# A change to a kernel

A Trainium2 kernel in Tile for eight cores. Each change is traced through the code before it is run; then its result is given, and at the end why.

## The inputs

From the reference program:

~~~python
D_MODEL = 1024
BATCH = 1
SEQ = 2048
DEPTH = 1
CHUNK = 64
Q_BLOCK = 128
EPS = 1e-6
FOX_HEADS = 8
FOX_HD = 64
FOX_W = FOX_HEADS * FOX_HD
MLA_HEADS = 8
MLA_NOPE = 64
MLA_ROPE = 32
MLA_V = 64
Q_LORA = 256
KV_LORA = 128
ROPE_THETA = 10000.0
MLA_W = MLA_HEADS * MLA_V
MIX_W = FOX_W + MLA_W
IN_SIZES = (FOX_W, FOX_W, FOX_W, FOX_HEADS, Q_LORA, KV_LORA, MLA_ROPE)
IN_COLS = int(sum(IN_SIZES))
IN_SPLITS = [int(s) for s in np.cumsum(IN_SIZES)[:-1]]
D_FF = 4 * D_MODEL
kernel_name = "hymba_fox_mla_sqrelu_block"
_drawn_inputs = setup_float32
def setup_float32(seed: int = 0) -> dict:
    key = jax.random.key(0)
    ks = jax.random.split(key, 16)
    L = DEPTH
    def w(k, shape, fan_in):
        return jax.random.normal(k, shape, jnp.float32) * fan_in ** -0.5
    def gain(k, shape):
        return 1.0 + 0.05 * jax.random.normal(k, shape, jnp.float32)
    return {
        "x": jax.random.normal(ks[0], (BATCH, SEQ, D_MODEL), jnp.float32),
        "g_mix": gain(ks[1], (L, D_MODEL)),
        "w_in": w(ks[2], (L, D_MODEL, IN_COLS), D_MODEL),
        "b_f": 3.0 + 0.5 * jax.random.normal(ks[3], (L, FOX_HEADS), jnp.float32),
        "g_q": gain(ks[4], (L, Q_LORA)),
        "w_q_up": w(ks[5], (L, Q_LORA, MLA_HEADS * (MLA_NOPE + MLA_ROPE)), Q_LORA),
        "g_kv": gain(ks[6], (L, KV_LORA)),
        "w_kv_up": w(ks[7], (L, KV_LORA, MLA_HEADS * (MLA_NOPE + MLA_V)), KV_LORA),
        "w_o": w(ks[8], (L, MIX_W, D_MODEL), MIX_W),
        "g_mlp": gain(ks[9], (L, D_MODEL)),
        "w_ff1": w(ks[10], (L, D_MODEL, D_FF), D_MODEL),
        "w_ff2": w(ks[11], (L, D_FF, D_MODEL), D_FF),
        "g_final": gain(ks[12], (D_MODEL,)),
    }
def setup_float32(seed=0):
    import zlib
    import numpy as np
    out = dict(_drawn_inputs(seed))
    spreads = {}
    factors = {'g_mix': 2.825, 'g_q': 8.0, 'g_kv': 8.0, 'g_mlp': 4.827}
    for name, (base, spread) in spreads.items():
        noise = np.random.default_rng([zlib.crc32(name.encode()), seed]).standard_normal(out[name].shape)
        drawn = base * np.exp(spread * noise) if base else spread * noise
        out[name] = __import__('jax').numpy.asarray(drawn.astype(out[name].dtype))
    for name, factor in factors.items():
        out[name] = (out[name] * factor).astype(out[name].dtype)
    return out
def setup_inputs():
    return {k: jnp.asarray(v).astype(jnp.bfloat16) for k, v in setup_float32(0).items()}
~~~

## The kernel

This version passes the check below.

~~~python
from contextlib import ExitStack
import numpy as np
import concourse.bass as bass
from concourse import mybir
from concourse.replica_groups import get_cc_xor_peer_info
F32 = mybir.dt.float32
F16 = mybir.dt.float16
BF = mybir.dt.bfloat16
ALU = mybir.AluOpType
ACT = mybir.ActivationFunctionType
AX = mybir.AxisListType
SAFE = 1e-30
GROUPS = [list(range(8))]
def input_shard_spec():
    return {}
def _consts():
    pos = np.arange(2048, dtype=np.float32)
    inv = (np.float32(10000.0) ** (-np.arange(16, dtype=np.float32) / np.float32(16))).astype(np.float32)
    ang = (pos[:, None] * inv[None, :]).astype(np.float32)
    cos, sin = np.cos(ang).astype(np.float32), np.sin(ang).astype(np.float32)
    c32 = np.concatenate([cos, cos], axis=1).T
    s32 = np.concatenate([sin, sin], axis=1).T
    csT = np.stack([np.tile(c32, (4, 1)), np.tile(s32, (4, 1))], axis=1).reshape(128, 4096)
    csR = np.concatenate([cos, cos, -sin, sin], axis=1).copy()
    ident = np.eye(128, dtype=np.float32)
    q = np.arange(128)[:, None]
    k = np.arange(128)[None, :]
    mf = np.where(k > q, -1e30, 0.0).astype(np.float32)
    mm = np.where((k // 64) > (q // 64), -1e30, 0.0).astype(np.float32)
    big = np.concatenate([ident, mf, mm], axis=1)
    a = np.arange(16) % 2 * 8 + np.arange(16) // 2
    U = (a[:, None] < a[None, :]).astype(np.float32)
    augf = np.zeros((33, 8, 2, 2, 128), np.float32)
    augf[0, :, 0], augf[1, :, 0] = -64.0, -1.0
    augf[2, :, 1], augf[3, :, 1] = 64.0, 1.0
    augf[32, :, 1] = -1.0
    augm = np.zeros((2, 8, 2, 2, 128), np.float32)
    augm[0, :, 1] = -1.0
    augm[1, :, 0, :, 0:64] = 1.0
    augm[1, :, 1, :, 64:128] = -60000.0
    augf, augm = (a.transpose(0, 2, 1, 3, 4) for a in (augf, augm))
    return csT, csR, big, U, augf.reshape(33, 4096), augm.reshape(2, 4096)
def kernel(tc, ins, outs):
    nc = tc.nc
    out = outs[0]
    csT, csR, big_np, U_np, augf_np, augm_np = _consts()
    with ExitStack() as es:
        def sb(name, bufs=1, **kw):
            return es.enter_context(tc.sbuf_pool(name=name, bufs=bufs, **kw))
        main = sb("main")
        qkp = tc.sbuf_pool(name="qk", bufs=1, side="right")
        qk = qkp.__enter__()
        ps = {
            n: es.enter_context(tc.psum_pool(name=f"ps_{n}", bufs=k)) for n, k in (("s", 2), ("g", 2), ("a", 2), ("m", 1), ("f", 1))
        }
        PE, POOL, DVE, ACTE = (getattr(mybir.EngineType, n) for n in ("PE", "Pool", "DVE", "Activation"))
        def pt(n, shape=(128, 512), dt=F32):
            return ps[n].tile(list(shape), dt, name=n)
        turn = [0]
        def pany():
            turn[0] += 1
            return pt("sga"[turn[0] % 3])
        qkf = qk.tile([128, 2, 8, 2, 128], F16, name="QKF")
        qkm = qk.tile([128, 2, 8, 2, 128], F16, name="QKM")
        QKF, QKM = (a[:].rearrange("p w r t i -> p r w t i") for a in (qkf, qkm))
        VALL = qk.tile([128, 8, 2, 2, 65], F16, name="VALL")
        FALL = main.tile([16, 128], F32, name="FALL")
        OTA = main.tile([128, 8, 128], F16, name="OTA")
        OTB = main.tile([128, 8, 128], F16, name="OTB")
        OT = [OTA, OTB]
        YA = nc.dram_tensor("ya", [8, 128, 1024], BF)
        ccs = ExitStack()
        cc = ccs.enter_context(
            tc.collective(
                replica_groups=GROUPS,
                sems=9,
                shared_outs=[qkf[0:64], qkm[0:96], VALL[:], FALL[:], OTA[:], OTB[:], YA[:, :, :]],
            )
        )
        def after(ins, dep):
            if dep is not None:
                tc.add_manual_dep(
                    ins.ins, dep.ins.name,
                    mybir.DependencyInfo(mybir.DependencyClass.Sync, mybir.DependencyReason.DATA), reason="paced load",
                )
        d_big = nc.inline_tensor(big_np.astype(mybir.dt.np(BF)), name="cbig")
        d_U = nc.inline_tensor(U_np, name="cU")
        d_csT = nc.inline_tensor(csT, name="ccsT")
        d_csR = nc.inline_tensor(csR, name="ccsR")
        d_augf = nc.inline_tensor(augf_np.astype(np.float16), name="caugf")
        d_augm = nc.inline_tensor(augm_np.astype(np.float16), name="caugm")
        p1 = tc.sbuf_pool(name="p1", bufs=1, side="right")
        p1c = p1.__enter__()
        bigc = main.tile([128, 384], BF, name="bigc")
        win = p1c.tile([128, 8, 1960], BF, name="win")
        win_d = ins["w_in"][0].rearrange("(k p) c -> p k c", p=128)
        xs = [main.tile([128, 1024], BF, name=f"x{t}") for t in range(2)]
        gall = p1c.tile([19, 128], BF, name="gall")
        warm = p1c.tile([128, 512], BF, name="warm")
        nc.vector.memset(warm[:], 0.0)
        nc.vector.memset(qkf[96:128], 0.0)
        nc.vector.memset(qkm[96:128], 0.0)
        pid = nc.scalar.partition_id()
        for t in range(2):
            nc.scalar.dma_start(out=xs[t][:], in_=ins["x"][0, bass.ds(pid * 128 + t * 1024, 128), :])
        nc.sync.dma_start(out=bigc[:], in_=d_big[:, :])
        nc.sync.dma_start(out=gall[0:8], in_=ins["g_mix"][0].rearrange("(k p) -> k p", p=128))
        nc.sync.dma_start(out=gall[8:10], in_=ins["g_q"][0].rearrange("(k p) -> k p", p=128))
        nc.sync.dma_start(out=gall[10:11], in_=ins["g_kv"][0].rearrange("(k p) -> k p", p=128))
        nc.sync.dma_start(out=gall[11:19], in_=ins["g_mlp"][0].rearrange("(k p) -> k p", p=128))
        nc.sync.dma_start(out=win[:, :, 1536:1960], in_=win_d[:, :, 1536:1960])
        csr = p1c.tile([128, 2, 64], F32, name="csr")
        cst = p1c.tile([128, 2, 2, 128], F32, name="cst")
        bf_ = main.tile([8, 1], F32, name="bf")
        bfh = main.tile([8, 1], BF, name="bfh")
        U = p1c.tile([16, 16], F32, name="U")
        gfin = main.tile([128, 1024], BF, name="gfin")
        pid_g = nc.gpsimd.partition_id()
        nc.gpsimd.dma_start(out=csr[:], in_=d_csR[:, :].rearrange("(t r) c -> r t c", t=2)[bass.ds(pid_g * 128, 128), :, :])
        nc.sync.dma_start(out=bfh[:], in_=ins["b_f"][0].rearrange("(k p) -> k p", p=1))
        for lo in (0, 256, 512, 768):
            nc.sync.dma_start(out=win[:, :, lo:lo + 256], in_=win_d[:, :, lo:lo + 256])
        nc.gpsimd.dma_start(
            out=cst[:].rearrange("p w t i -> p (w t) i"),
            in_=d_csT[:, :].rearrange("c (w r) -> c w r", w=4)[:, :, bass.ds(pid_g * 128, 128)],
        )
        wqr = p1c.tile([128, 2, 8, 96], BF, name="wqr")
        wkr = p1c.tile([128, 8, 2, 64], BF, name="wkr")
        wqn = p1c.tile([128, 2, 512], BF, name="wqn")
        wqp = p1c.tile([128, 2, 2, 256], BF, name="wqp")
        wkv = p1c.tile([128, 2, 8, 64], BF, name="wkv")
        nc.sync.dma_start(
            out=wqr[:].rearrange("p k h c -> p k (h c)"), in_=ins["w_q_up"][0].rearrange("(k p) c -> p k c", p=128)
        )
        nc.sync.dma_start(out=wkr[:].rearrange("p h w d -> p (h w d)"), in_=ins["w_kv_up"][0])
        nc.sync.dma_start(out=U[:], in_=d_U[:, :])
        nc.sync.dma_start(out=qkf[64:97].rearrange("p w r t i -> p (w r t i)"), in_=d_augf[:, :])
        for n, row in enumerate((96, 127)):
            nc.sync.dma_start(out=qkm[row:row + 1].rearrange("p w r t i -> p (w r t i)"), in_=d_augm[n:n + 1, :])
        nc.sync.dma_start(out=win[:, :, 1024:1536], in_=win_d[:, :, 1024:1536])
        idb = bigc[:, 0:128]
        maskf = bigc[:, 128:256]
        maskm = bigc[:, 256:384]
        id16 = main.tile([128, 128], F16, name="id16")
        gT = main.tile([128, 19], F32, name="gT")
        gm, glat, gml = gT[:, 0:8], gT[:, 8:11], gT[:, 11:19]
        mhalf = main.tile([128, 2], F32, name="mhalf")
        one = main.tile([128, 1], F16, name="one")
        ones16 = p1c.tile([16, 128], F32, name="ones16")
        sV = p1c.tile([128, 8, 2, 2, 65], F16, name="sV")
        wA = sb("wA")
        wo = wA.tile([128, 8, 1024], BF, name="wo")
        W1 = [wA.tile([128, 8, 1024], BF, name=f"W1_{c}") for c in range(3)]
        junk = p1c.tile([128, 1024], BF, name="junk")
        def rms(ss, n):
            r = main.tile([128, n], F32, name="rstd", bufs=4)
            nc.gpsimd.tensor_scalar(out=r[:], in0=ss[:], scalar1=1e-6, scalar2=None, op0=ALU.add)
            nc.gpsimd.tensor_tensor(out=r[:], in0=r[:], in1=mhalf[:, 0:n], op=ALU.pow)
            return r
        front = ExitStack()
        front.enter_context(tc.manual_schedule(engines={PE, POOL, DVE, ACTE}))
        wp = pt("a")
        for i in range(10):
            nc.tensor.matmul(wp[:], warm[:, 0:128], warm[:], start=True, stop=True)
        nc.gpsimd.memset(mhalf[:], -0.5)
        nc.gpsimd.memset(ones16[:], 1.0)
        nc.gpsimd.memset(one[:], 1.0)
        nc.gpsimd.memset(sV[:, :, :, :, 64:65], 1.0)
        nc.vector.tensor_copy(id16[:], idb)
        nc.scalar.preload_act_table_set("natural_log_exp_and_others")
        hT = p1c.tile([128, 8, 2, 128], F16, name="hT")
        gp = pt("m", (128, 19), BF)
        nc.tensor.transpose(gp[:], gall[:], bigc[0:19, 0:19])
        for i in range(2):
            nc.tensor.matmul(wp[:], warm[:, 0:128], warm[:], start=True, stop=True)
        for t in range(2):
            ss = main.tile([128, 1], F32, name="ss", bufs=4)
            nc.scalar.activation(junk[:], xs[t][:], ACT.Square, scale=1.0 / 32, accum_out=ss[:])
            r = rms(ss, 1)
            dr = p1c.tile([128, 128], F16, name="dr", bufs=2)
            nc.vector.tensor_scalar(out=dr[:], in0=idb, scalar1=r[:, 0:1], scalar2=None, op0=ALU.mult)
            if t == 0:
                nc.vector.tensor_copy(gT[:], gp[:])
            for e in range(2):
                tp = pt("sg"[e], (128, 4, 128))
                for k in range(4):
                    nc.tensor.matmul(
                        tp[:, k, :], xs[t][:, (e * 4 + k) * 128:(e * 4 + k + 1) * 128], dr[:], start=True, stop=True
                    )
                nc.vector.tensor_tensor(
                    out=hT[:, e * 4:e * 4 + 4, t, :], in0=tp[:],
                    in1=gm[:, e * 4:e * 4 + 4].unsqueeze(2).to_broadcast([128, 4, 128]), op=ALU.mult,
                )
        def hTk(k):
            return hT[:, k].rearrange("p t i -> p (t i)")
        latT = p1c.tile([128, 3, 2, 128], F16, name="latT")
        krT = p1c.tile([128, 2, 128], F16, name="krT")
        z = p1c.tile([8, 256], F32, name="z")
        lns = []
        def latents(t):
            pl = pt("a")
            for k in range(8):
                nc.tensor.matmul(pl[:, 0:424], hT[:, k, t, :], win[:, k, 1536:1960], start=(k == 0), stop=(k == 7))
            ss = main.tile([128, 2], F32, name="ss2", bufs=2)
            nc.scalar.activation(junk[:, 0:256], pl[:, 8:264], ACT.Square, scale=1.0 / 16, accum_out=ss[:, 0:1])
            nc.scalar.activation(
                junk[:, 256:384], pl[:, 264:392], ACT.Square, scale=float(128 ** -0.5), accum_out=ss[:, 1:2]
            )
            r = rms(ss, 2)
            ln = p1c.tile([128, 424], F16, name="ln", bufs=2)
            t1 = p1c.tile([128, 32], F32, name="t1", bufs=2)
            t2 = p1c.tile([128, 32], F32, name="t2", bufs=2)
            nc.vector.tensor_copy(ln[:, 416:424], pl[:, 0:8])
            nc.vector.tensor_tensor(out=t1[:], in0=pl[:, 392:424], in1=csr[:, t, 0:32], op=ALU.mult)
            nc.vector.tensor_tensor(out=t2[:, 0:16], in0=pl[:, 408:424], in1=csr[:, t, 32:48], op=ALU.mult)
            nc.vector.tensor_tensor(out=t2[:, 16:32], in0=pl[:, 392:408], in1=csr[:, t, 48:64], op=ALU.mult)
            nc.vector.tensor_tensor(out=ln[:, 384:416], in0=t1[:], in1=t2[:], op=ALU.add)
            nc.vector.tensor_scalar(out=ln[:, 0:256], in0=pl[:, 8:264], scalar1=r[:, 0:1], scalar2=None, op0=ALU.mult)
            nc.vector.tensor_scalar(out=ln[:, 256:384], in0=pl[:, 264:392], scalar1=r[:, 1:2], scalar2=None, op0=ALU.mult)
            lns.append(ln)
        def latents_T(t):
            ln = lns[t]
            tp = pt("f", (128, 4, 128), F16)
            nc.tensor.transpose(tp[0:40, 3, :], ln[:, 384:424], id16[:])
            for k in range(3):
                nc.tensor.transpose(tp[:, k, :], ln[:, k * 128:(k + 1) * 128], id16[:])
            nc.vector.tensor_scalar(
                out=z[:, t * 128:(t + 1) * 128], in0=tp[32:40, 3, :], scalar1=bf_[:, 0:1], scalar2=None, op0=ALU.add
            )
            nc.vector.tensor_copy(krT[64:96, t, :], tp[0:32, 3, :])
            nc.vector.tensor_tensor(
                out=latT[:, :, t, :], in0=tp[:, 0:3, :], in1=glat.unsqueeze(2).to_broadcast([128, 3, 128]), op=ALU.mult
            )
        def latk(k):
            return latT[:, k].rearrange("p t i -> p (t i)")
        sF = p1c.tile([64, 8, 512], F16, name="sF")
        def foxqk(w, cp):
            pq = pany()
            for j in range(2):
                lo = w * 512 + (cp * 2 + j) * 128
                for k in range(8):
                    nc.tensor.matmul(
                        pq[:, j * 256:(j + 1) * 256], win[:, k, lo:lo + 128], hTk(k), start=(k == 0), stop=(k == 7)
                    )
            pv = pq[:].rearrange("p (j f) -> p j f", j=2)
            dst = sF[:, cp * 4:cp * 4 + 4, w * 256:(w + 1) * 256].rearrange("p (j e) f -> p j e f", e=2)
            nc.scalar.copy(dst[:, :, 0, :], pv[0:64])
            nc.vector.tensor_copy(dst[:, :, 1, :], pv[64:128])
        def send_qk(dst, rows, src, w, sem):
            inc = cc.remote_dma_broadcast_einops(
                dst[0:rows, w].rearrange("p r t i -> p r (t i)"), src[0:rows, :, w * 256:(w + 1) * 256],
                remote_sem=cc.sems[sem], rearrange="R p S f -> S p R f",
            )
            cc.wait_inc(cc.sems[sem], inc, acquire=[dst[0:rows, w]])
        def tok(b):
            return b % 8, b // 8
        SC = (0.125, float(96 ** -0.5))
        order = [(hd, b) for hd in range(2) for b in range(8)]
        order += [(0, 8), (0, 9), (1, 8), (0, 10), (1, 9), (0, 11), (1, 10), (0, 12), (1, 11), (0, 13), (1, 12), (0, 14),
                  (0, 15), (1, 13), (1, 14), (1, 15)]
        m16s, mxs, PTs, avs, o_sb = {}, {}, {}, {}, {}
        def s_unit(i, c, redo=False):
            hd, b = order[i]
            QK = QKF if hd == 0 else QKM
            K = 128 if hd == 0 else 127
            R, t = tok(b)
            q = QK[0:K, R, 0, t, :]
            nch = b // 4 + 1
            if c == 0:
                m16s[i] = main.tile([128, 1], F16, name="m16r" if redo else "m16", bufs=2 if redo else 8)
                if nch > 1:
                    mxs[i] = main.tile([128, 4], F32, name="mxr" if redo else "mx", bufs=2 if redo else 8)
            n = min(4, b + 1 - c * 4)
            Rc, tc_ = tok(c * 4)
            s = pt("s")
            last = c == nch - 1
            if hd == 0:
                nc.tensor.matmul(
                    s[:, 0:n * 128], q, QK[0:K, Rc:Rc + n, 1, tc_, :], start=True, stop=not last, skip_group_check=True
                )
                if last:
                    nc.tensor.matmul(
                        s[:, (n - 1) * 128:n * 128], idb, maskf, start=False, stop=True, skip_group_check=True
                    )
            else:
                m = n - 1 if last else n
                if m:
                    nc.tensor.matmul(s[:, 0:m * 128], q, QK[0:K, Rc:Rc + m, 1, tc_, :], start=True, stop=True)
                if last:
                    nc.tensor.matmul(
                        s[:, m * 128:n * 128], QK[:, R, 0, t, :], QK[:, R, 1, t, :], start=True, stop=True
                    )
            dst = m16s[i][:, 0:1] if nch == 1 else mxs[i][:, c:c + 1]
            nc.vector.tensor_reduce(out=dst, in_=s[:, 0:n * 128], axis=AX.X, op=ALU.max)
            if last and nch > 1:
                nc.vector.tensor_reduce(out=m16s[i][:, 0:1], in_=mxs[i][:, 0:nch], axis=AX.X, op=ALU.max)
        near = {}
        def near_scores(b0):
            m = near[b0] = main.tile([128, 4], F16, name="near", bufs=2)
            for e in range(2):
                s = pt("s")
                for j in range(2):
                    b = b0 + e * 2 + j
                    R, t = tok(b)
                    q = QKF[:, R, 0, t, :]
                    Rp, tp = tok(max(b - 1, 0))
                    for n, (Rk, tk, diag) in enumerate(((Rp, tp, b == 0), (R, t, True))):
                        o = s[:, j * 256 + n * 128:j * 256 + n * 128 + 128]
                        nc.tensor.matmul(o, q, QKF[:, Rk, 1, tk, :], start=True, stop=not diag, skip_group_check=True)
                        if diag:
                            nc.tensor.matmul(o, idb, maskf, start=False, stop=True, skip_group_check=True)
                nc.vector.tensor_reduce(
                    out=m[:, e * 2:e * 2 + 2], in_=s[:].rearrange("p (j k) -> p j k", j=2), axis=AX.X, op=ALU.max
                )
        def near_rows(b0):
            R0, t = tok(b0)
            tp = pt("m", (1, 4, 128), F16)
            for j in range(4):
                nc.tensor.transpose(tp[:, j, :], near[b0][:, j:j + 1], id16[:])
            nc.vector.tensor_copy(QKF[96:97, R0:R0 + 4, 0, t, :], tp[:])
        units = [(i, g) for i, (hd, b) in enumerate(order) for g in range(b // 4 + 1)]
        first = {}
        for u, (i, g) in enumerate(units):
            first.setdefault(i, u)
        latents(0)
        latents(1)
        nc.vector.tensor_copy(bf_[:], bfh[:])
        foxqk(0, 0)
        latents_T(0)
        for k in range(2):
            pr = wqp[:, k].rearrange("p w (h c) -> p w h c", c=32)
            nc.vector.tensor_copy(pr[:, 0], wqr[:, k, :, 64:96])
            nc.vector.tensor_scalar(
                out=pr[:, 1, :, 0:16], in0=wqr[:, k, :, 80:96], scalar1=-1.0, scalar2=None, op0=ALU.mult
            )
            nc.vector.tensor_copy(pr[:, 1, :, 16:32], wqr[:, k, :, 64:80])
        foxqk(0, 1)
        latents_T(1)
        az = p1c.tile([8, 256], F32, name="az")
        lf = p1c.tile([8, 256], F32, name="lf")
        nc.vector.scalar_tensor_tensor(out=az[:], in0=z[:], scalar=-1.0, in1=z[:], op0=ALU.mult, op1=ALU.max)
        nc.scalar.activation(az[:], az[:], ACT.Exp, scale=-1.0)
        nc.scalar.activation(az[:], az[:], ACT.Ln, bias=1.0)
        nc.vector.scalar_tensor_tensor(out=lf[:], in0=z[:], scalar=0.0, in1=az[:], op0=ALU.min, op1=ALU.subtract)
        nc.gpsimd.tensor_copy(wkv[:, 1], wkr[:, :, 1])
        for k in range(2):
            nc.gpsimd.tensor_copy(wqn[:, k].rearrange("p (h c) -> p h c", c=64), wqr[:, k, :, 0:64])
        nc.gpsimd.tensor_copy(wkv[:, 0], wkr[:, :, 0])
        inc = cc.remote_dma_broadcast_einops(
            FALL[:], lf[:], remote_sem=cc.sems[0], rearrange="R S (t i) -> S (R t) i", sizes={"t": 2}
        )
        cc.wait_inc(cc.sems[0], inc, acquire=[FALL[:]])
        sM = p1c.tile([128, 8, 512], F16, name="sM")
        nc.gpsimd.tensor_copy(
            sM[64:96, :, 256:512], krT[64:96].rearrange("p t i -> p (t i)").unsqueeze(1).to_broadcast([32, 8, 256])
        )
        send_qk(qkf, 64, sF, 0, 1)
        foxqk(1, 0)
        foxqk(1, 1)
        send_qk(qkf, 64, sF, 1, 7)
        cs = p1c.tile([16, 128], F32, name="cs")
        def cum():
            nc.vector.tensor_tensor_scan(
                out=cs[:], data0=ones16[:], data1=FALL[:], initial=0.0, op0=ALU.mult, op1=ALU.add
            )
        def forget_rows():
            po = pt("m", (128, 1))
            nc.tensor.matmul(po[0:16, :], U[:], cs[:, 127:128], start=True, stop=True)
            off = main.tile([16, 1], F32, name="off")
            nc.vector.tensor_copy(off[:], po[0:16, :])
            nc.vector.tensor_scalar(out=cs[:], in0=cs[:], scalar1=off[:, 0:1], scalar2=8.0, op0=ALU.add, op1=ALU.mult)
            cp_ = p1c.tile([64, 128], F16, name="cp")
            nc.vector.tensor_scalar(out=cp_[0:16], in0=cs[:], scalar1=1.0 / 64, scalar2=None, op0=ALU.mult)
            nc.vector.scalar_tensor_tensor(
                out=cp_[32:48], in0=cp_[0:16], scalar=-64.0, in1=cs[:], op0=ALU.mult, op1=ALU.add
            )
            for row, side, w, q in ((64, 1, 0, nc.sync), (66, 0, 0, nc.scalar), (65, 1, 1, nc.sync), (67, 0, 1, nc.scalar)):
                q.dma_start(
                    out=qkf[row:row + 1, side].rearrange("p r t i -> p (r t) i"), in_=cp_[w * 32:w * 32 + 16, :]
                )
        def rope_mm(c):
            pq = pany()
            for w in range(2):
                for k in range(2):
                    nc.tensor.matmul(
                        pq[:, w * 256:(w + 1) * 256], wqp[:, k, w, c * 128:(c + 1) * 128], latk(k),
                        start=(k == 0), stop=(k == 1),
                    )
            return pq
        def rope_out(c, pq):
            tab = p1c.tile([128, 2, 256], F32, name="tab", bufs=2)
            nc.vector.tensor_tensor(
                out=tab[:], in0=pq[:].rearrange("p (w f) -> p w f", w=2), in1=cst[:].rearrange("p w t i -> p w (t i)"),
                op=ALU.mult,
            )
            qr = p1c.tile([128, 256], F16, name="qr", bufs=2)
            nc.vector.tensor_tensor(out=qr[:], in0=tab[:, 0], in1=tab[:, 1], op=ALU.add)
            for j in range(4):
                nc.vector.tensor_copy(sM[64:96, c * 4 + j, 0:256], qr[j * 32:(j + 1) * 32])
        def nope_mm(src, cp):
            pk = pany()
            for j in range(2):
                c = cp * 2 + j
                o = pk[:, j * 256:(j + 1) * 256]
                if src == 0:
                    for k in range(2):
                        nc.tensor.matmul(o, wqn[:, k, c * 128:(c + 1) * 128], latk(k), start=(k == 0), stop=(k == 1))
                else:
                    wk = wkv[:, 0, c * 2:c * 2 + 2].rearrange("p h d -> p (h d)")
                    nc.tensor.matmul(o, wk, latk(2), start=True, stop=True)
            return pk
        def nope_out(src, cp, pk):
            pv = pk[:].rearrange("p (j f) -> p j f", j=2)
            dst = sM[0:64, cp * 4:cp * 4 + 4, src * 256:(src + 1) * 256].rearrange("p (j e) f -> p j e f", e=2)
            nc.scalar.copy(dst[:, :, 0, :], pv[0:64])
            if src == 0:
                nc.scalar.copy(dst[:, :, 1, :], pv[64:128])
            else:
                nc.vector.tensor_copy(dst[:, :, 1, :], pv[64:128])
        def v_fox(t):
            pv = pany()
            for k in range(8):
                nc.tensor.matmul(pv[:], hT[:, k, t, :], win[:, k, 1024:1536], start=(k == 0), stop=(k == 7))
            nc.scalar.copy(sV[:, :, 0, t, 0:64], pv[:].rearrange("p (h d) -> p h d", d=64))
        def v_mla(t):
            pv = pany()
            nc.tensor.matmul(pv[:], latT[:, 2, t, :], wkv[:, 1].rearrange("p h d -> p (h d)"), start=True, stop=True)
            nc.scalar.copy(sV[:, :, 1, t, 0:64], pv[:].rearrange("p (h d) -> p h d", d=64))
        v_fox(0)
        cum()
        v_mla(0)
        forget_rows()
        pr = [rope_mm(c) for c in range(2)]
        rope_out(0, pr[0])
        v_fox(1)
        v_mla(1)
        inc = cc.remote_dma_broadcast_einops(
            VALL[:].rearrange("p r w t i -> p r (w t i)"),
            sV[:].rearrange("p r w t i -> p r (w t i)"),
            remote_sem=cc.sems[3],
            rearrange="R p S f -> S p R f",
        )
        cc.wait_inc(cc.sems[3], inc, acquire=[VALL[:]])
        rope_out(1, pr[1])
        pq = [nope_mm(0, c) for c in range(2)]
        for c in range(2):
            nope_out(0, c, pq[c])
        send_qk(qkm, 96, sM, 0, 2)
        near_scores(0)
        pk = [nope_mm(1, c) for c in range(2)]
        near_rows(0)
        for c in range(2):
            nope_out(1, c, pk[c])
        send_qk(qkm, 96, sM, 1, 8)
        front.close()
        p1.__exit__(None, None, None)
        wB = sb("wB", reuse_waits="tile")
        W1.append(wB.tile([128, 8, 1024], BF, name="W1_3"))
        W2 = [wB.tile([128, 8, 1024], BF, name=f"W2_{c}") for c in range(3)]
        gate = main.tile([1, 8], F16, name="gate")
        paced = [nc.gpsimd.tensor_copy(gate[:], qkm[0:1, 1, 0, 0, 0:8])] * 3
        def load(o, i):
            dma = nc.sync.dma_start(out=o, in_=i)
            after(dma, paced[-3])
            paced.append(dma)
        wo_d = ins["w_o"][0].rearrange("(a r d) c -> a d r c", a=2, d=64)
        w1_d = ins["w_ff1"][0].rearrange("(k p) f -> p k f", p=128)
        w2_d = ins["w_ff2"][0].rearrange("(k p) c -> p k c", p=128)
        for a in range(2):
            for r in range(0, 8, 4):
                load(wo[a * 64:(a + 1) * 64, r:r + 4], wo_d[a, :, r:r + 4])
        for c in range(4):
            for k in range(0, 8, 2):
                load(W1[c][:, k:k + 2], w1_d[:, k:k + 2, c * 1024:(c + 1) * 1024])
        for c in range(3):
            for k in range(0, 8, 2):
                load(W2[c][:, k:k + 2], w2_d[:, c * 8 + k:c * 8 + k + 2, :])
        load(gfin[:], ins["g_final"][:].partition_broadcast(128))
        att = sb("att", reuse_waits="tile")
        sO = [att.tile([128, 8, 128], F16, name=f"sO{t}") for t in range(2)]
        recs = att.tile([128, 2, 16], F32, name="recs")
        nsafe = att.tile([1, 3], mybir.dt.int32, name="nsafe")
        h2T = [att.tile([128, 8, 128], F16, name=f"h2T{t}") for t in range(2)]
        jk = att.tile([128, 1024], BF, name="jk")
        x1 = [att.tile([128, 1024], F32, name=f"x1_{t}") for t in range(2)]
        def m_unit(i):
            hd, b = order[i]
            R, t = tok(b)
            tp = pt("m", (1, 128), F16)
            nc.tensor.transpose(tp[:], m16s[i][:], id16[:])
            nc.scalar.copy((QKF if hd == 0 else QKM)[96:97, R, 0, t, :], tp[:])
        def g_unit(i, g):
            hd, b = order[i]
            QK = QKF if hd == 0 else QKM
            R, t = tok(b)
            K = 128 if hd == 0 else 127
            q = QK[0:K, R, 0, t, :]
            n = min(4, b + 1 - g * 4)
            big = pt("g")
            for j in range(n):
                kb = g * 4 + j
                Rj, tj = tok(kb)
                o = big[:, j * 128:(j + 1) * 128]
                diag = kb == b
                if diag and hd == 1:
                    nc.tensor.matmul(o, QK[:, R, 1, t, :], QK[:, R, 0, t, :], start=True, stop=True)
                else:
                    nc.tensor.matmul(o, QK[0:K, Rj, 1, tj, :], q, start=True, stop=not diag)
                    if diag:
                        nc.tensor.matmul(o, maskf, idb, start=False, stop=True)
            PT = PTs[i, g] = qk.tile([128, 512], BF, name="PT", bufs=6)
            nc.scalar.activation(PT[:, 0:n * 128], big[:, 0:n * 128], ACT.Exp, scale=SC[hd])
        def a_unit(i, g):
            hd, b = order[i]
            R, t = tok(b)
            n = min(4, b + 1 - g * 4)
            j0, b0 = b % 4, b - b % 4
            if g == 0 and j0 == 0:
                avs[hd, b0] = pt("a", (128, 4, 65))
            av = avs[hd, b0]
            PT = PTs.pop((i, g))
            for j in range(n):
                kb = g * 4 + j
                Rj, tj = tok(kb)
                nc.tensor.matmul(
                    av[:, j0, :], PT[:, j * 128:(j + 1) * 128], VALL[:, Rj, hd, tj, :], start=(kb == 0), stop=(kb == b),
                    skip_group_check=True,
                )
            if b == b0 + 3 and g == b // 4:
                a_out(hd, b0, av)
        def a_out(hd, b0, av):
            rec = recs[:, hd, b0:b0 + 4]
            nc.vector.reciprocal(rec, av[:, :, 64])
            if b0 not in o_sb:
                o_sb[b0] = att.tile([128, 4, 128], F16, name="o", bufs=3)
            nc.vector.tensor_tensor(
                out=o_sb[b0][:, :, hd * 64:(hd + 1) * 64], in0=av[:, :, 0:64],
                in1=rec.unsqueeze(2).to_broadcast([128, 4, 64]), op=ALU.mult,
            )
        spans = ((0, 8), (8, 12), (12, 16))
        oks = {}
        def check(n):
            b0, b1 = spans[n]
            low = att.tile([128, 1], F32, name="low", bufs=2)
            oks[n] = att.tile([128, 1], F16, name="ok", bufs=2)
            nc.vector.tensor_reduce(out=low[:], in_=recs[:, 0, b0:b1], axis=AX.X, op=ALU.min)
            nc.vector.tensor_scalar(out=oks[n][:], in0=low[:], scalar1=SAFE, scalar2=None, op0=ALU.is_ge)
        def count(n):
            p = pt("m", (1, 1))
            nc.tensor.matmul(p[:], oks[n][:], one[:], start=True, stop=True)
            nc.vector.tensor_copy(nsafe[:, n:n + 1], p[:])
        def guard(n):
            b0, b1 = spans[n]
            R0, t = tok(b0)
            v = nc.values_load(nsafe[0:1, n:n + 1], engines=[PE, ACTE, DVE])
            with tc.If(v < 128):
                nc.vector.memset(QKF[96:97, R0:R0 + b1 - b0, 0, t, :], 0.0)
                for c0 in range(b0, b1, 4):
                    redo(c0)
        def redo(b0):
            R0, t = tok(b0)
            for b in range(b0, b0 + 4):
                i = order.index((0, b))
                for c in range(b // 4 + 1):
                    s_unit(i, c, True)
                m_unit(i)
            av = pt("f", (128, 4, 65))
            for kb in range(b0 + 4):
                Rk, tk = tok(kb)
                j0 = max(0, kb - b0)
                big = pt("s")
                nc.tensor.matmul(
                    big[:, j0 * 128:512], QKF[:, Rk, 1, tk, :], QKF[:, R0 + j0:R0 + 4, 0, t, :], start=True,
                    stop=kb < b0, skip_group_check=True,
                )
                if kb >= b0:
                    nc.tensor.matmul(
                        big[:, j0 * 128:(j0 + 1) * 128], maskf, idb, start=False, stop=True, skip_group_check=True
                    )
                nc.scalar.activation(jk[:, j0 * 128:512], big[:, j0 * 128:512], ACT.Exp, scale=SC[0])
                for j in range(j0, 4):
                    nc.tensor.matmul(
                        av[:, j, :], jk[:, j * 128:(j + 1) * 128], VALL[:, Rk, 0, tk, :], start=kb == 0, stop=kb == b0 + j,
                        skip_group_check=True,
                    )
            a_out(0, b0, av)
        def o_unit(b0):
            tp = pt("f", (128, 4, 128), F16)
            for j in range(4):
                nc.tensor.transpose(tp[:, j, :], o_sb[b0][:, j, :], id16[:])
            R, t = tok(b0)
            nc.vector.tensor_copy(sO[t][:, R:R + 4, :], tp[:])
        u2 = att.tile([128, 32, 128], BF, name="u2")
        def exchange_o(t):
            inc = cc.remote_dma_broadcast_einops(
                OT[t][:], sO[t][:], remote_sem=cc.sems[4 + t], rearrange="R p S f -> S p R f"
            )
            cc.wait_inc(cc.sems[4 + t], inc, acquire=[OT[t][:]])
        def proj_o(t, c):
            p = pt("s" if t else "f")
            for r in range(8):
                nc.tensor.matmul(p[:], OT[t][:, r, :], wo[:, r, c * 512:(c + 1) * 512], start=(r == 0), stop=(r == 7))
            nc.vector.tensor_tensor(
                out=x1[t][:, c * 512:(c + 1) * 512], in0=p[:], in1=xs[t][:, c * 512:(c + 1) * 512], op=ALU.add
            )
            if c == 0:
                return
            ss = main.tile([128, 1], F32, name="ss", bufs=4)
            nc.scalar.activation(jk[:], x1[t][:], ACT.Square, scale=1.0 / 32, accum_out=ss[:])
            r = rms(ss, 1)
            h2[t] = att.tile([128, 1024], F16, name="h2", bufs=1)
            nc.vector.tensor_scalar(out=h2[t][:], in0=x1[t][:], scalar1=r[:, 0:1], scalar2=None, op0=ALU.mult)
        h2 = {}
        def h2_T(t):
            tp = pt("f", (128, 8, 128), F16)
            for k in range(8):
                nc.tensor.transpose(tp[:, k, :], h2[t][:, k * 128:(k + 1) * 128], id16[:])
            nc.vector.tensor_tensor(
                out=h2T[t][:], in0=tp[:], in1=gml.unsqueeze(2).to_broadcast([128, 8, 128]), op=ALU.mult
            )
        def ff1(t, f0, n, p):
            for j in range(n):
                f = f0 + j
                for k in range(8):
                    nc.tensor.matmul(
                        p[:, j * 128:(j + 1) * 128], W1[f // 8][:, k, (f % 8) * 128:(f % 8 + 1) * 128], h2T[t][:, k, :],
                        start=(k == 0), stop=(k == 7),
                    )
            r = att.tile([128, 512], F16, name="r", bufs=2)
            if t == 0 and f0 % 4 == 0:
                nc.vector.tensor_scalar(
                    out=r[:, 0:n * 128], in0=p[:, 0:n * 128], scalar1=0.0, scalar2=None, op0=ALU.max
                )
            else:
                nc.scalar.activation(r[:, 0:n * 128], p[:, 0:n * 128], ACT.Relu)
            nc.gpsimd.tensor_tensor(
                out=u2[:, f0:f0 + n, :].rearrange("p a b -> p (a b)"), in0=r[:, 0:n * 128], in1=r[:, 0:n * 128],
                op=ALU.mult,
            )
        def ff2_new(t):
            return dict(ss=main.tile([128, 4], F32, name="ssf", bufs=2), xg=att.tile([128, 1024], F32, name="xg"), n=0)
        def ff2(p, lo, w, f0=0, f1=32):
            for f in range(f0, f1):
                nc.tensor.matmul(
                    p[:, 0:w], u2[:, f, :], W2[f // 8][:, f % 8, lo:lo + w], start=(f == 0), stop=(f == 31),
                    skip_group_check=True,
                )
        def ff2_out(t, p, lo, w, st):
            xc = x1[t][:, lo:lo + w]
            nc.vector.tensor_tensor(out=xc, in0=p[:, 0:w], in1=xc, op=ALU.add)
            n = st["n"]
            nc.scalar.activation(jk[:, 0:w], xc, ACT.Square, scale=1.0 / 32, accum_out=st["ss"][:, n:n + 1])
            st["n"] = n + 1
            if lo + w < 1024:
                nc.vector.tensor_tensor(out=st["xg"][:, lo:lo + w], in0=xc, in1=gfin[:, lo:lo + w], op=ALU.mult)
            else:
                st["last"] = lo
        def finish(t, st):
            ss = main.tile([128, 1], F32, name="ss", bufs=4)
            nc.vector.tensor_reduce(out=ss[:], in_=st["ss"][:, 0:st["n"]], axis=AX.X, op=ALU.add)
            r = rms(ss, 1)
            y = att.tile([128, 1024], BF, name="y", bufs=1)
            lo = st["last"]
            nc.scalar.mul(y[:, 0:256], st["xg"][:, 0:256], r[:, 0:1])
            nc.vector.tensor_scalar(
                out=y[:, 256:lo], in0=st["xg"][:, 256:lo], scalar1=r[:, 0:1], scalar2=None, op0=ALU.mult
            )
            nc.vector.scalar_tensor_tensor(
                out=y[:, lo:], in0=x1[t][:, lo:], scalar=r[:, 0:1], in1=gfin[:, lo:], op0=ALU.mult, op1=ALU.mult
            )
            rows = out[0, t * 1024:(t + 1) * 1024, :].rearrange("(r p) f -> p r f", p=128)
            if t == 0:
                inc = cc.remote_dma_broadcast_einops(
                    YA[:, :, :].rearrange("r p f -> p r f"), y[:], remote_sem=cc.sems[6], repeat="R p f -> S p R f"
                )
                cc.wait_inc(cc.sems[6], inc, acquire=[YA[:, :, :]])
                nc.sync.dma_start(out=rows.rearrange("p r f -> r p f"), in_=YA[:, :, :])
                return
            nc.sync.dma_start(out=rows[:, 0, :], in_=y[:])
            got = W1[0]
            near, far = range(1, 4), range(4, 8)
            for arm in tc.SwitchCoreId([POOL]):
                rank = arm.logical % 8
                routes = {
                    r: get_cc_xor_peer_info(arm.logical - rank + r, r, node_id_4=arm.node_id_4) for r in range(1, 8)
                }
                if rank:
                    to = routes[rank]
                    c2.remote_dma(
                        got[:, rank, :], y[:], remote_sem=c2.sems[0 if rank in near else 1], pid=to.peer_pid,
                        routing_id=to.peer_routing_id, dma_engine_mask=to.peer_dma_mask,
                    )
                else:
                    c2.wait_entry_barrier(synchronizes=[got[:]])
                    for n, rs in enumerate((near, far)):
                        c2.wait_inc(
                            c2.sems[n], sum(bin(routes[r].peer_dma_mask).count("1") for r in rs),
                            acquire=[got[:, rs[0]:rs[-1] + 1, :]],
                        )
            for rs in (near, far):
                nc.sync.dma_start(out=rows[:, rs[0]:rs[-1] + 1, :], in_=got[:, rs[0]:rs[-1] + 1, :])
        back = ExitStack()
        back.enter_context(tc.manual_schedule(engines={PE}))
        LEAD, MLEAD, LAG = 7, 2, 2
        fill = {}
        def at(u, what):
            fill.setdefault(u, []).append(what)
        def send_a():
            o_unit(0)
            o_unit(4)
            exchange_o(0)
        def done(hd, b):
            i = order.index((hd, b))
            return first[i] + b // 4 + LAG
        su = [u for u in range(len(units)) if order[units[u][0]][0]]
        mi = [i for i in range(len(order)) if order[i][0]]
        for b0 in (4, 8, 12):
            u = first[order.index((0, b0))]
            at(max(0, u - 5), lambda b0=b0: near_scores(b0))
            at(max(1, u - 3), lambda b0=b0: near_rows(b0))
        for n, (b0, b1) in enumerate(spans):
            u = done(0, b1 - 1)
            at(u, lambda n=n: check(n))
            at(u + 3, lambda n=n: count(n))
            at(u + 7, lambda n=n: guard(n))
        u = done(1, 7)
        at(u + 1, send_a)
        at(u + 10, lambda: proj_o(0, 0))
        at(u + 12, lambda: proj_o(0, 1))
        at(u + 18, lambda: h2_T(0))
        for n in range(16):
            at(u + 20 + 2 * n, lambda n=n: ff1(0, 2 * n, 2, pt("f")))
        at(done(1, 11) + 2, lambda: o_unit(8))
        for u in range(len(units) + LAG):
            while su and su[0] <= u + LEAD:
                s_unit(*units[su.pop(0)])
            while mi and first[mi[0]] <= u + MLEAD:
                m_unit(mi.pop(0))
            if u < len(units):
                g_unit(*units[u])
            if u >= LAG:
                a_unit(*units[u - LAG])
            for what in fill.pop(u, ()):
                what()
        o_unit(12)
        exchange_o(1)
        qkp.__exit__(None, None, None)
        late = sb("late", side="right", reuse_waits="tile")
        W2.append(late.tile([128, 8, 1024], BF, name="W2_3"))
        for k in range(0, 8, 2):
            load(W2[3][:, k:k + 2], w2_d[:, 24 + k:24 + k + 2, :])
        for u in sorted(fill):
            for what in fill[u]:
                what()
        st0 = ff2_new(0)
        pa, pb = pt("g"), pt("a")
        ff2(pa, 0, 512, 0, 24)
        proj_o(1, 0)
        proj_o(1, 1)
        ff2(pb, 512, 512, 0, 24)
        h2_T(1)
        ff2(pa, 0, 512, 24, 32)
        ff2_out(0, pa, 0, 512, st0)
        ff2(pb, 512, 512, 24, 32)
        ff2_out(0, pb, 512, 512, st0)
        finish(0, st0)
        for f0 in range(0, 32, 4):
            ff1(1, f0, 4, pany())
        ccs.close()
        with tc.collective(replica_groups=GROUPS, sems=2, shared_outs=[W1[0][:]]) as c2:
            st1 = ff2_new(1)
            for lo, w in ((0, 512), (512, 256), (768, 256)):
                p = pany()
                ff2(p, lo, w)
                ff2_out(1, p, lo, w, st1)
            finish(1, st1)
        back.close()
~~~

## The check

Each version is built for the chip and then run in the instruction-level simulator with its race detector on. The run must end, and the outputs must be finite and agree with the reference within bounds. A version can fail by a data race, a semaphore race, a deadlock, NaN or inf, wrong values, a read of memory that it has not written, or a refusal by the build. The simulator fills memory that was never written with NaN and refuses most reads of bytes that still belong to an earlier tile. Tile gives a tile its slot at its first write; tiles of one tag take their slots in the order in which the code first writes them, while other ready work may be reordered; a deadlock over slots is found when the kernel is built.

## Change 1, to the kernel above

~~~diff
--- before.py
+++ after.py
@@ -171,9 +171,9 @@
         hT = p1c.tile([128, 8, 2, 128], F16, name="hT")
         gp = pt("m", (128, 19), BF)
         nc.tensor.transpose(gp[:], gall[:], bigc[0:19, 0:19])
-        for i in range(2):
-            nc.tensor.matmul(wp[:], warm[:, 0:128], warm[:], start=True, stop=True)
         for t in range(2):
+            for i in range((5, 6)[t]):
+                nc.tensor.matmul(wp[:], warm[:, 0:128], warm[:], start=True, stop=True)
             ss = main.tile([128, 1], F32, name="ss", bufs=4)
             nc.scalar.activation(junk[:], xs[t][:], ACT.Square, scale=1.0 / 32, accum_out=ss[:])
             r = rms(ss, 1)
@@ -295,10 +295,10 @@
             if last and nch > 1:
                 nc.vector.tensor_reduce(out=m16s[i][:, 0:1], in_=mxs[i][:, 0:nch], axis=AX.X, op=ALU.max)
         near = {}
-        def near_scores(b0):
-            m = near[b0] = main.tile([128, 4], F16, name="near", bufs=2)
+        def near_mm(b0, pool="s"):
+            ts = []
             for e in range(2):
-                s = pt("s")
+                s = pt(pool)
                 for j in range(2):
                     b = b0 + e * 2 + j
                     R, t = tok(b)
@@ -309,9 +309,16 @@
                         nc.tensor.matmul(o, q, QKF[:, Rk, 1, tk, :], start=True, stop=not diag, skip_group_check=True)
                         if diag:
                             nc.tensor.matmul(o, idb, maskf, start=False, stop=True, skip_group_check=True)
+                ts.append(s)
+            return ts
+        def near_max(b0, ts):
+            m = near[b0] = main.tile([128, 4], F16, name="near", bufs=2)
+            for e, s in enumerate(ts):
                 nc.vector.tensor_reduce(
                     out=m[:, e * 2:e * 2 + 2], in_=s[:].rearrange("p (j k) -> p j k", j=2), axis=AX.X, op=ALU.max
                 )
+        def near_scores(b0):
+            near_max(b0, near_mm(b0))
         def near_rows(b0):
             R0, t = tok(b0)
             tp = pt("m", (1, 4, 128), F16)
@@ -398,7 +405,7 @@
             for j in range(4):
                 nc.vector.tensor_copy(sM[64:96, c * 4 + j, 0:256], qr[j * 32:(j + 1) * 32])
         def nope_mm(src, cp):
-            pk = pany()
+            pk = pt("g") if src else pany()
             for j in range(2):
                 c = cp * 2 + j
                 o = pk[:, j * 256:(j + 1) * 256]
@@ -446,9 +453,12 @@
         for c in range(2):
             nope_out(0, c, pq[c])
         send_qk(qkm, 96, sM, 0, 2)
-        near_scores(0)
         pk = [nope_mm(1, c) for c in range(2)]
+        n0 = near_mm(0)
+        near_max(0, n0)
+        n4 = near_mm(4, "a")
         near_rows(0)
+        near_max(4, n4)
         for c in range(2):
             nope_out(1, c, pk[c])
         send_qk(qkm, 96, sM, 1, 8)
@@ -714,7 +724,8 @@
             return first[i] + b // 4 + LAG
         su = [u for u in range(len(units)) if order[units[u][0]][0]]
         mi = [i for i in range(len(order)) if order[i][0]]
-        for b0 in (4, 8, 12):
+        at(1, lambda: near_rows(4))
+        for b0 in (8, 12):
             u = first[order.index((0, b0))]
             at(max(0, u - 5), lambda b0=b0: near_scores(b0))
             at(max(1, u - 3), lambda b0=b0: near_rows(b0))
@@ -728,8 +739,9 @@
         at(u + 10, lambda: proj_o(0, 0))
         at(u + 12, lambda: proj_o(0, 1))
         at(u + 18, lambda: h2_T(0))
+        late_ff = (len(units) - 1, len(units), len(units) + 1)
         for n in range(16):
-            at(u + 20 + 2 * n, lambda n=n: ff1(0, 2 * n, 2, pt("f")))
+            at(u + 20 + 2 * n if n < 13 else late_ff[n - 13], lambda n=n: ff1(0, 2 * n, 2, pt("f")))
         at(done(1, 11) + 2, lambda: o_unit(8))
         for u in range(len(units) + LAG):
             while su and su[0] <= u + LEAD:
@@ -769,7 +781,7 @@
         ccs.close()
         with tc.collective(replica_groups=GROUPS, sems=2, shared_outs=[W1[0][:]]) as c2:
             st1 = ff2_new(1)
-            for lo, w in ((0, 512), (512, 256), (768, 256)):
+            for lo, w in ((0, 512), (512, 384), (896, 128)):
                 p = pany()
                 ff2(p, lo, w)
                 ff2_out(1, p, lo, w, st1)
~~~

### Trace

1. The hunks, in order.
   - Hunk 1: the two warm matmuls before the `t` loop become 5 at t=0 and 6 at t=1, into `wp` (pool a).
   - Hunks 2 and 3: `near_scores` splits into `near_mm(b0, pool)` (PE, two PSUM tiles) and `near_max` (DVE, tile `near`, bufs 2).
   - Hunk 4: `nope_mm(1, c)` takes `pt("g")` instead of `pany()`, so `turn` shifts by two.
   - Hunk 5: front order becomes nope_mm(1), near_mm(0) in s, near_max(0), near_mm(4) in a, near_rows(0), near_max(4), nope_out(1).
   - Hunk 6: `near_rows(4)` is placed at u=1 and `near_scores(4)` leaves the back loop.
   - Hunk 7: ff1 pieces n=13..15 move to u = len-1, len, len+1.
   - Hunk 8: the last FF2 column split becomes 512/384/128.

2. Warm matmuls. `wp = pt("a")` is one of two a slots. Does keeping it alive longer block `latents`? `latents(0)` takes the second a slot. `latents(1)` takes `wp`'s slot, whose last writer is the sixth matmul at t=1, earlier in the PE order. Operands `warm[:, 0:128]` and `warm[:]` are memset. Nothing reads `wp`, and each matmul is start/stop on its own. The hT products go to pools s and g, and `gp` sits in m, so no other group shares that bank. This closes.

3. Slots around hunk 5. With `"sga"[turn % 3]`, the first increment gives g. The sequence is foxqk g, a, s, g; v_fox(0) a; v_mla(0) s; rope g, a; v_fox(1) s; v_mla(1) g; nope(0) a, s.
   - The two new g tiles replace rope(0) and v_mla(1), read by `rope_out(0, pr[0])` and the copy in `v_mla(1)`, both written earlier.
   - The two s tiles of near_mm(0) replace v_fox(1) and nope(0,1), read by earlier copies.
   - The two a tiles of near_mm(4) replace rope(1) and nope(0,0), read by `rope_out(1, pr[1])` and `nope_out(0, 0, ...)`, also earlier.

   No slot waits on a later reader.

4. Could the fixed engine orders form a cycle? PE: nope(1,0), nope(1,1), near_mm(0), near_mm(4), three groups of tiles all separate, then the transposes of near_rows(0). DVE: near_max(0), the row copy, near_max(4), its half of nope_out(1). The transposes wait on near_max(0), which waits only on near_mm(0). The row copy waits on the transposes, and near_max(4) waits on near_mm(4), before those transposes on PE. ACT's half of nope_out(1) waits only on PE. No edge turns back.

5. Across cores: near_mm waits for the QKF broadcasts on sems 1 and 7, whose sends precede it. The sem 2 send needs only nope_out(0). The sem 8 send needs nope_out(1), behind near_max on DVE, which in turn depends on sems 1 and 7 and local work, never on sem 8. Each semaphore of `cc` still gets one broadcast and one wait, so counts do not change.

6. What near_mm(4) reads. b runs 4..7, tok gives R=4..7, t=0; the previous block gives Rp=3..6, t=0.
   - `QKF[:, R, 0, t, :]` covers 128 rows: 0-63 from `acquire=[dst[0:rows, w]]`, 64-67 from the `forget_rows` DMAs over all r and t, 68-96 from `caugf`, 97-127 from `memset(qkf[96:128], 0.0)`.
   - Row 96 on the query side must still be zero. `near_rows(0)` writes `QKF[96:97, R0:R0 + 4, 0, t, :]` with R0=0, so R=0..3 on w=0.
   - near_mm(4) reads w=0 only at R=4..7; Rp=3 is read on w=1. Disjoint.

   All bytes exist and the maxima match the former ones.

7. PSUM groups of near_mm. For b=4, j=0: columns 0-127 have start and stop in one matmul (diag False). Columns 128-255 have start, then the mask with stop. A later start clears the has_written bits of the whole bank, not its data, as the Trainium skill's PSUM page states. Each two-step sum is adjacent on PE, with no start between its matmuls. For b=0 each column group is also a start followed directly by its mask. The values stand.

8. Tile `near` has two buffers: near[0], near[4], then near[8] in the back. near[8] is first written at u=24-5=19, and needs near[0] released by near_rows(0) in the front. near[12], at 45-5=40, needs near[4] released by near_rows(4) at u=1. It lives in `main`, so closing `p1` leaves it alone. Is row 96 for block 4 ready in time? Before, first[(0,4)]=4 gave max(1, 1)=1, the same place. g_unit for b=4 starts at u=4. Closed.

9. The a pool entering the back: avs[0,0] first writes at u=2, avs[0,4] at u=6. Both n4 tiles are read by near_max(4) in the front, so these slots free with no dependence on later PE work.

10. The late FF1. Units: 12 + 12 for blocks 0-7, then eight of 3 and eight of 4, giving 24 + 24 + 32 = 80. done(1,7) = 22 + 1 + 2 = 25. Pieces n=0..12 land at 45..69; n=13, 14, 15 land at 79, 80, 81. The loop runs `range(len(units) + LAG)`, u=0..81, so all three run before `o_unit(12)`.
   - Pool f has one slot. guard(2) lands at 69 + 7 = 76, with `pt("f")` in redo(12), whose `a_out` reader is inside the same If. Pieces at 79-81 follow it in tile order. o_unit(12) follows 81. A crossing would need the slot's reader to come later, and `r` is written by ACT (n=13, 15) or DVE (n=14, f0=28) with no such need.
   - `r` has two buffers, freed by the GpSimd product, which reads and writes SBUF only.
   - u2 chunks 26..31 are written here; `ff2(pa, 0, 512, 0, 24)` reads 0..23 and the remainder follows later. W1[3] loads do not depend on ff1.
   - h2T[0] is written at u=43 and not rewritten. Closed.

11. `turn` after hunk 4: 12 at the end of the front. The eight ff1(1) tiles take turns 13..20, the last three 21 s, 22 g, 23 a. pa in g and pb in a are read by ff2_out before ff1(1) begins. u2 is overwritten by ff1(1) after the t=0 ff2 reads. No held slot blocks them.

12. The last split. Windows 0-511, 512-895, 896-1023. The second ends at 896 < 1024, so `xg` gets 512-895. The third sets `st["last"] = 896`. finish reads xg 0-255 on ACT and `xg[:, 256:lo]` = 256-895 on DVE, all written, and y 896-1023 comes from x1 and gfin. Three sums fill `ss` columns 0-2, and `st["n"]` is 3. Every width is at most 512 fp32, one bank.

13. Weighing. The riskiest new access is near_mm(4) reading QKF in the front while row 96 is being filled; `R0:R0 + 4` with R0=0 keeps the write off R=4..7, and `acquire=[dst[0:rows, w]]` covers the broadcast rows. The one-slot f pool after guard(2) is next, closed by code order. No fault emerged; the forecast is a pass.

Verdict before the run: it passes the check (chance of passing: 91 in 100).

### Result

The version passed the check.

## Why change 1 passed

A near version deadlocked:

~~~text
concourse.bass_interp.DeadlockException: Deadlock detected!
Tile a_545 (needed by I-546, InstMatmult from kernel.py::309) is waiting for a slot of tag 'a' (without tag= or offset=, a tile's tag is its name) of pool 'ps_a' (bufs=2); all of that tag's slots are held by a_517, a_538.
If the tiles on a line above must be live at the same time, raise bufs= for their tag or give some of them another tag.
Core 0, ins I-547, InstMatmult from kernel.py::309 deadlocked waiting for instruction I-546, InstMatmult from kernel.py::309 to start in instruction I-547
[cut]
~~~

From that version to this one:

~~~diff
--- before.py
+++ after.py
@@ -406,5 +406,5 @@
                 nc.vector.tensor_copy(sM[64:96, c * 4 + j, 0:256], qr[j * 32:(j + 1) * 32])
         def nope_mm(src, cp):
-            pk = pany()
+            pk = pt("g") if src else pany()
             for j in range(2):
                 c = cp * 2 + j
~~~

The place most easily broken is PSUM pool `ps_a`, bufs=2. `n4 = near_mm(4, "a")` writes two tiles of tag `a`, both live until `near_max(4, n4)`, so both slots must be free or have readers that come earlier.

The line that keeps this right is `pk = pt("g") if src else pany()`. Here `turn` stands at 12 after `nope_mm(0, ...)`, and the last two `a` tiles are rope_mm(1) and nope_mm(0, 0). Their readers, `rope_out(1, pr[1])` and `nope_out(0, 0, ...)`, come earlier.

The near version uses `pk = pany()`: turns 13 and 14 give g and a. So nope_mm(1, 1) takes an `a` slot, read only in `nope_out(1, c, pk[c])`. The first near_mm(4) tile takes the other slot and the second finds none. That fits the message: `a_545` waits while `a_517` (likely nope_mm(1, 1)) and `a_538` (likely the first near tile) hold both slots.

Under the fixed DVE order, `nope_out(1, ...)`'s DVE copy follows `near_max(4, n4)`, whose second reduce waits for `a_545`; its first reduce, the reader of `a_538`, stands behind the row copy of `near_rows(0)`, which waits for transposes that follow `a_545`'s matmuls on PE: a cycle.

The deciding rule, that a slot frees only after its tile's last use, and that under manual order this use keeps its written place on its engine, fits the code and the message.

The trace in hindsight. The forecast was right. Steps 3 and 4 decided it: the slot list and the PE/DVE order close the very cycle that the near version meets.

Step 5 is false twice. "The sem 2 send needs only nope_out(0)": it also sends `sM` rows 64-95, columns 0-255, written by `rope_out(0, ...)` and `rope_out(1, ...)`. And near_max "depends on sems 1 and 7 and local work": rows 66-67 on the query side and 64-65 on the key side come from `forget_rows`, through `FALL` and sem 0. Both extra sources are written earlier, so no cycle follows.

Step 6 names a wrong source: in `QKF[:, R, 0, t, :]`, `forget_rows` writes only rows 66 and 67 (its side 0 entries), and rows 64 and 65 keep the constants from `caugf`. All 128 rows are still written, so its conclusion holds.

Step 13 ranks the row-96 access riskiest, where the near run shows the `a` slots were. The pass settles the doubts about row 96, pool f and the 896 split in the simulator; the chip was not run.

To carry over. When two live tiles are moved into a two-slot PSUM tag under manual engine order, count the rotating allocator's turns, and check that no tile holding that tag has its reader after the new tiles' reader on the same engine, or, on any engine, behind other work that waits for the new tiles or for PE instructions that follow their matmuls.
